# A change to a kernel

A Trainium2 kernel in raw Bass. Each change is traced through the code before it is run; then its result is given, and at the end why.

## The inputs

From the reference program:

~~~python
D_MODEL = 1024
BATCH = 1
SEQ = 256
DEPTH = 2
GRID_W = 64
CTX_LEN = 256
BLOCK = 128
ROPE_BASE = 10000.0
EPS = 1e-6
NEG_INF = -1e30
DA_HEADS = 4
DA_DIM = 32
DA_VDIM = 2 * DA_DIM
HY_WIDTH = 256
HY_SHORT = 3
HY_BANDS = 16
HY_EMB = 1 + 2 * HY_BANDS
HY_FF = 64
HY_SHIFT = 0.05
HY_FAST_DECAY = 0.3
HY_SLOW_DECAY = 1.5
HY_TARGET = 1e-2
WA_HEADS = 4
WA_KV_HEADS = 2
WA_GROUP = WA_HEADS // WA_KV_HEADS
WA_DIM = 64
WINDOW = 128
CF_WIDTH = 256
CF_TAPS = 31
N_BRANCH = 4
BRANCH_W = 256
N_GROUPS = 4
EXP_PER_GROUP = 4
N_EXPERTS = N_GROUPS * EXP_PER_GROUP
TOP_K = 2
D_EXPERT = 512
MOE_BLOCK = 256
OFF_A = 0
W_A = 4 * DA_HEADS * DA_DIM + DA_HEADS * DA_VDIM
OFF_B = OFF_A + W_A
W_B = 3 * HY_WIDTH
OFF_C = OFF_B + W_B
W_C = (WA_HEADS + 2 * WA_KV_HEADS) * WA_DIM
OFF_D = OFF_C + W_C
W_D = 2 * CF_WIDTH
OFF_G = OFF_D + W_D
D_IN = OFF_G + N_BRANCH * D_MODEL
kernel_name = 'hybrid_diffusion_trunk'
~~~

The reference program's inputs, by name, type and shape:

~~~text
x: float32 [1, 256, 1024]
c: float32 [1, 1024]
ctx: float32 [1, 256, 1024]
c_ctx: float32 [1024]
w_mod: float32 [2, 1024, 6144]
b_mod: float32 [2, 6144]
norm1_g: float32 [2, 1024]
norm2_g: float32 [2, 1024]
w_in: float32 [2, 1024, 6656]
b_gate: float32 [2, 4096]
da_qn: float32 [2, 32]
da_kn: float32 [2, 32]
da_lam: float32 [2, 4, 32]
da_subln: float32 [2, 64]
hy_conv_w: float32 [2, 3, 768]
hy_conv_b: float32 [2, 768]
hf_w1: float32 [2, 33, 64]
hf_b1: float32 [2, 64]
hf_w2: float32 [2, 64, 64]
hf_b2: float32 [2, 64]
hf_w3: float32 [2, 64, 64]
hf_b3: float32 [2, 64]
hf_w4: float32 [2, 64, 512]
hf_freq: float32 [2, 64]
hy_bias: float32 [2, 256]
wa_qn: float32 [2, 64]
wa_kn: float32 [2, 64]
wa_sink: float32 [2, 4]
cf_dw_w: float32 [2, 31, 256]
cf_dw_b: float32 [2, 256]
cf_ln_g: float32 [2, 256]
cf_ln_b: float32 [2, 256]
w_branch: float32 [2, 4, 256, 1024]
w_out: float32 [2, 1024, 1024]
w_rg: float32 [2, 1024, 4]
b_rg: float32 [2, 4]
w_re: float32 [2, 1024, 16]
b_re: float32 [2, 16]
w1: float32 [2, 16, 1024, 512]
w3: float32 [2, 16, 1024, 512]
w2: float32 [2, 16, 512, 1024]
~~~

## The kernel

This version passes the check below. Parts that the changes do not touch are left out, as marked.

~~~python
import math
from contextlib import ExitStack
import concourse.bass as bass
from concourse import mybir
import numpy as np
ALU = mybir.AluOpType
ACT = mybir.ActivationFunctionType
AX = mybir.AxisListType
F32 = mybir.dt.float32
I32 = mybir.dt.int32
U32 = mybir.dt.uint32
P = 128
D = 1024
KD = D // P
DEPTH = 2
SEQ = 256
TILES = 4
# ... lines 18 to 20 left out
PAIRS = NE // 2
# ... lines 22 to 24 left out
BRANCHES = (3, 1, 0, 2)
# ... lines 26 to 44 left out
def constants():
# ... lines 46 to 93 left out
    before = (i[:, None] < i[None]) / 256.0
# ... lines 95 to 99 left out
    parts = dict(ident=np.eye(P), feat=featT, win=tiles(win2), mean=np.full((P, P), 1 / 256), dft=tiles(dft),
                 idft=tiles(idft), mask=mask.reshape(P, -1),
                 cosa=ca, sina=sa, cosc=cc, sinc=sc, rank=rank, before=before, expert=expert, token=token, slot=slot, heads=heads)
    at, off = {}, 0
    for n, a in parts.items():
        at[n] = (off, a.shape[1])
        off += a.shape[1]
    return np.concatenate(list(parts.values()), 1).astype(np.float32), at
# ... lines 108 to 112 left out
def with_side(l):
    return live(l) == TILES
def room(l):
    return HALF + (SIDE if with_side(l) else 0)
# ... lines 117 to 121 left out
TURN = {m: i for i, m in enumerate(MATRICES)}
LAST_W2 = [("w2", PAIRS - 1, two) for two in range(2)]
SIDE_AT = P * PAIRS
MORE_AT = SIDE_AT + HALF * PAIRS
MORE_MAX = max(more_blocks(l) for l in range(DEPTH)) * NE * P
# ... lines 127 to 129 left out
def spread(main, side):
    out, n = [], 0
    for i, g in enumerate(main):
# ... lines 133 to 138 left out
def settled(groups):
    groups, i = list(groups), 1
# ... lines 141 to 162 left out
def filter_groups(l):
    net = [[("T", ("hf", l, n)), ("V", ("hfarg", l, n)), ("S", ("hfsin", l, n))] for n in (1, 2, 3)]
# ... lines 165 to 168 left out
def norm_steps(l, n, tiles):
    out = [("S", ("sq", l, n, t)) for t in tiles]
    out += [("V", ("rstd", l, n, tiles[0], tiles[-1] + 1))]
    out += [("V", ("scale", l, n, t)) for t in tiles]
    return out
def modulated_half(l, n, half):
    out = [("V", ("modfin", l, n, half))]
    for k in range(4 * half, 4 * half + 4):
        out += [("T", ("hT", l, n, k)), ("V" if k % 2 else "S", ("hTout", l, n, k))]
    return out
def modulated_steps(l, n):
    return modulated_half(l, n, 0) + modulated_half(l, n, 1)
# ... lines 181 to 195 stand in the diff
def layer_order(l):
    tt = live(l)
    mods = [mod_steps(l, [c]) for c in range(4, 12)]
    pads = [("V", ("pads", l)), ("S", ("lamexp", l)), ("V", ("lam", l))]
    if l == 0:
        net, spectrum = filter_groups(l)
# ... lines 202 to 281 left out
    half = len(units) // 2
# ... lines 283 to 290 left out
    for t in range(tt):
        for hf in range(2):
            o += [("T", ("wo", l, t, hf))]
            if t == hf == 0 and spectrum:
                o += spectrum[0]
            if t == tt - 1 and hf == 1:
                o += [("S", ("sq", l, 2, u)) for u in range(t)] + [("V", ("rstd", l, 2, 0, t))]
            o += [("V", ("xup", l, t, hf))]
# ... lines 299 to 303 left out
    for t in range(tt):
        for hf in range(2):
            o += [("T", ("hb", l, t, hf)), ("S", ("hbout", l, t, hf))]
# ... lines 307 to 309 left out
    if not with_side(l):
        o += [("V", ("firstrows", l))]
    o += [("T", ("list", l)), ("V", ("list", l))]
    if with_side(l):
        o += [("V", ("sideslots", l)), ("T", ("sidelist", l)), ("V", ("sidelist", l))]
    o += [("V", ("weights1", l)), ("S", ("rexp", l)), ("V", ("weights2", l))]
    if not with_side(l):
# ... lines 317 to 323 stand in the diff
    if l + 1 < DEPTH:
        return o + boundary_steps(l)
    for t in range(tt):
        for hf in range(2):
            o += [("V", ("mixgate", l, t, hf))]
            o += [("V", ("xhalf", l, t, hf))]
    return o
def chunks_of(name):
    kind, l, rest = name[0], name[1], name[2:]
    if kind == "mod":
        return [("wmod", l, rest[0])]
    if kind in ("zD", "zDrest", "zAq", "zAk", "zC"):
# ... lines 336 to 344 left out
    if kind == "experts":
# ... lines 346 to 349 left out
COUNT = {e: {n: i + 1 for i, n in enumerate(STEPS[e])} for e in "TVSP"}
def plan_ring():
    last = {c: n for n in STEPS["T"] for c in chunks_of(n)}
    chunks = list(dict.fromkeys(c for n in STEPS["T"] for c in chunks_of(n)))
# ... lines 354 to 357 left out
    held, places, before = [None] * RING, [], []
    freed = {"w1": -0.3, "w3": -0.2, "w2": -0.1}
    for i, c in enumerate(chunks):
# ... lines 361 to 368 left out
CHUNK_AT = {name: i for i, (name, _) in enumerate(CHUNKS)}
def loads_before(i):
    return sum(PAIRS if CHUNKS[j][0][0] in ("w1", "w3", "w2") else 1
               for j in range(i) if PLACE[j] == PLACE[i])
def readers(name):
    kind, l, rest = name[0], name[1], name[2:]
    one = {"mod": ("S", "modrow"), "modT": ("V", "modcol"),
           "zB": ("S", "zBout"), "hf": ("V", "hfarg"), "hf4": ("V", "hfwin"), "fnorm": ("V", "fnorms"),
           "fdft": ("S", "fdftout"), "lnmean": ("V", "xc"), "lnvar": ("V", "lnv"), "vxT": ("S", "vxTout"),
           "dft": ("S", "dftout"), "idft": ("V", "hyout"), "gate": ("S", "gtanh"), "br": ("V", "gmul"),
           "zAq": ("S", "zAqout"), "zAk": ("S", "zAkout"), "zC": ("S", "zCout"),
# ... lines 380 to 386 stand in the diff
    if kind == "modB":
        return [(spreader(rest[0]), ("modgate", l, *rest))]
    if kind == "yA":
        return [("S", ("ysqA", l, *rest))]
    if kind == "hTpair":
        return [("V" if rest[0] % 2 else "S", ("hTpairout", l, *rest))]
    if kind == "hT":
        return [("V" if rest[1] % 2 else "S", ("hTout", l, *rest))]
    if kind in ("zD", "zDrest"):
        return [("S" if rest[0] >= 2 else "V", ("zDout", l, *rest))]
    if kind in ("sA", "sC"):
        return [("S", ("ex" + kind[1], l, *rest[:2]))]
    if kind == "experts":
        return [("V", ("experts", l)), ("S", ("experts", l))]
    raise KeyError(kind)
def plan_banks():
    bank, earlier, last_in, held, at = {}, {}, {}, set(), 0
# ... lines 404 to 409 left out
        while at in held:
            at = (at + 1) % BANKS
        bank[name], earlier[name] = at, last_in.get(at)
# ... lines 413 to 415 left out
        at = (at + 1) % BANKS
# ... lines 417 to 422 left out
def check_order():
    at = {s: i for i, s in enumerate(ORDER)}
# ... lines 425 to 428 left out
def build_trunk(nc, xin, ccol, const, cols, rows, hfw, wr, wmod, win, wbr, wout, w1, w3, w2, out):
    with ExitStack() as ctx:
# ... lines 431 to 434 left out
        x = sb("x", [P, TILES, D])
        hT = sb("hT", [P, KD, 512])
# ... lines 437 to 443 left out
        wide = sb("wide", [P, 4 * D])
# ... lines 445 to 478 left out
        n_ = sb("n_", [P, 5240])
        def part(t, at, *shape):
            size = int(np.prod(shape))
            ap = t[:, at:at + size]
            if len(shape) == 2:
                return ap.rearrange("p (a b) -> p a b", a=shape[0])
            if len(shape) == 3:
                return ap.rearrange("p (a b c) -> p a b c", a=shape[0], b=shape[1])
            return ap
# ... lines 488 to 495 left out
        hf = part(m, 4096, 2, 512)
# ... lines 497 to 500 left out
        sq = part(m, 5120, 2, 512)
        zc = part(m, 6152, TILES, 512)
        qktc = part(m, 8200, 3, 512)
        rt = part(n_, 4608, 2, 256)
        gbc = part(m, 0, 2, D)
        xg = part(m, 2048, D)
# ... lines 507 to 511 left out
        ysb = part(m, 6144, D)
# ... lines 513 to 522 left out
        pw = part(m, 7872, 2, TILES)
# ... lines 524 to 539 left out
        block_token = part(m, 7721, 3)
        mixing = part(m, 1024, 2, P)
        ud = part(n_, 0, 2, 2, 286)
        cv = part(n_, 1144, 2, 512)
        thd = part(n_, 2168, 2, 512)
        sqd = part(n_, 3192, 2, 512)
# ... lines 546 to 552 stand in the diff
        zero = sb("zero", [P, (MORE_AT + MORE_MAX) // P])
        y2 = hT[:, :, :].rearrange("p k n -> p (k n)").rearrange("p (t d) -> p t d", t=4)
        xn = wide[:, :].rearrange("p (t d) -> p t d", t=4)
        acc = wide[:, :].rearrange("p (k n) -> p k n", k=KD)
        ps = ctx.enter_context(nc.psum_tensor("ps", [P, BANKS, 512], F32))
        h2_dram = nc.dram_tensor("h2_scratch", (TILES * P, D), F32, kind="Internal").ap()
        y_dram = nc.dram_tensor("y_scratch", (MORE_AT + MORE_MAX, D), F32, kind="Internal").ap()
        list_dram = nc.dram_tensor("list_scratch", (MORE_AT + MORE_MAX, 1), U32, kind="Internal").ap()
        weight_dram = nc.dram_tensor("weight_scratch", (MORE_AT + MORE_MAX, 1), F32, kind="Internal").ap()
        def c(name, cols_=None):
            at, n = CONST_AT[name]
            return con[:, at:at + n]
        ident = c("ident")
# ... lines 566 to 573 left out
        def bank(name):
            return ps[:, bank_of(name), :]
        tensor_done, vector_done, scalar_done, pool_done = (
            sem("tensor_done"), sem("vector_done"), sem("scalar_done"), sem("pool_done"))
# ... lines 578 to 591 left out
        waited = sem("waited")
# ... lines 593 to 613 left out
        y_mixed = sem("y_mixed")
        half_mixed = sem("half_mixed")
# ... lines 616 to 632 left out
        y_gathered = [sem(f"y_gathered{t}") for t in range(TILES)]
# ... lines 634 to 642 left out
        done_of = {"T": tensor_done, "V": vector_done, "S": scalar_done, "P": pool_done}
        def tensor(*name):
            return COUNT["T"][name]
        def vector(*name):
            return COUNT["V"][name]
# ... lines 648 to 655 left out
        odd_at = {"w1": n_[:, 0:WCH], "w3": hT[:, :, :].rearrange("p k n -> p (k n)"), "w2": wide[:, :]}
# ... lines 657 to 659 left out
        early = {
# ... lines 661 to 666 left out
            ("w3", 1): [(row[:, 0:512].unsqueeze(1), "branches"), (part(n_, 4096, 1, 512), "branches"), (spare[:, :, :], "branches"),
                        (part(n_, 4608, 1, 512), "router"), (wrt[:, :, :, :].rearrange("p l k n -> p (l k n)").unsqueeze(1), "router"),
# ... lines 669 to 695 left out
        def last_reader(w, l):
            if with_side(l):
# ... lines 698 to 701 left out
        def _(sp):
# ... lines 703 to 736 left out
            for i, (name, _) in enumerate(CHUNKS):
                if BEFORE[i] is not None:
                    old, last = CHUNKS[BEFORE[i]]
                    if old[0] in experts_weights:
                        counted = PAIRS if with_side(old[1]) else (old[1] + 1) * PAIRS
# ... lines 742 to 746 left out
                if name[0] in experts_weights:
# ... lines 748 to 761 left out
                    if l:
                        sp.wait_ge(scalar_done, scalar("sq", l, 2, live(l) - 1))
                        load_early(("w1", 1), ("w1", 1, 1), "norm")
                    sp.wait_ge(tensor_done, tensor("hb", l, live(l) - 1, 1))
                    if with_side(l):
                        sp.wait_ge(side_gathered, 16)
                    sp.dma_start(odd_at["w3"], w3[l, 1]).then_inc(odd_landed["w3"], 16)
                    if not with_side(l):
                        load_early(("w3", 1), ("w3", 1, 1), "router")
                    sp.wait_ge(h2_stored, 16 * (live(l) + l * live(0)))
                    if not with_side(l):
                        sp.wait_ge(tokens_turned, base + 1)
                    sp.dma_start(odd_at["w2"], w2[l, 1]).then_inc(odd_landed["w2"], 16)
                    if not with_side(l):
# ... lines 776 to 796 left out
                    with sp.If(count > room(l)):
                        sp.wait_ge(last_reader("w2", l), base + PAIRS)
                        with sp.Fori(0, more_blocks(l)) as b:
                            with sp.Fori(0, NE) as e:
# ... lines 801 to 804 left out
                                if with_side(l):
                                    rows_at = y_dram[MORE_AT:MORE_AT + more_blocks(l) * NE * P, :].rearrange(
# ... lines 807 to 811 left out
                if name == ("win", 1, 0):
                    sp.wait_ge(y_gathered[live(0) - 1], 32)
# ... lines 814 to 831 left out
            for t in range(2):
                for half in range(2):
                    at = slice(half * 512, half * 512 + 512)
# ... lines 835 to 838 left out
        def _(pe):
# ... lines 840 to 846 left out
            for n, name in enumerate(STEPS["T"]):
                kind, l, rest = name[0], name[1], name[2:]
                W = 128 * live(l)
# ... lines 850 to 864 left out
                elif kind == "modT":
                    pe.wait_ge(scalar_done, scalar("modrow", l, *rest))
                    for j in range(4):
                        last = pe.transpose(b[:, j * P:(j + 1) * P], mr[:, rest[0] % 2, j * P:(j + 1) * P], ident)
                    last.then_inc(tensor_done, 1)
                elif kind == "modB":
                    ch, v = rest
                    pe.wait_ge(vector_done, vector("modcol", l, ch))
                    for k in range(4):
                        gate = mod[:, l, ch // 2, ch % 2 * 4 + k, v:v + 1]
                        last = pe.transpose(b[:, k * P:(k + 1) * P], gate.broadcast_to([P, P]), ident)
                    last.then_inc(tensor_done, 1)
                elif kind == "hT":
# ... lines 878 to 894 left out
                elif kind in ("zD", "zDrest", "zB", "gate"):
# ... lines 896 to 913 left out
                    for k in range(k0, k1):
                        last = pe.matmul(b[:, 0:W], w[:, k, jj * P:(jj + 1) * P], hT[:, k, 0:W],
                                         start=(k == 0), stop=(k == KD - 1))
                    last.then_inc(tensor_done, 1)
                elif kind in ("zAq", "zAk", "zC"):
# ... lines 919 to 926 left out
                    for k in range(KD):
                        last = pe.matmul(b[:, 0:wid], hT[:, k, t * P:(t + 1) * P], w[:, k, 0:wid],
                                         start=(k == 0), stop=(k == KD - 1))
                    last.then_inc(tensor_done, 1)
                elif kind == "hf":
# ... lines 932 to 977 left out
                elif kind == "vxT":
                    (i,) = rest
                    pe.wait_ge(vector_done, vector("vx", l))
                    for s in range(streams(l)):
                        for cch in range(2):
                            at = s * 256 + cch * P
                            last = pe.transpose(b[:, at:at + P], hu[:, 4 + cch, s, i * P:(i + 1) * P], ident)
# ... lines 985 to 1002 left out
                elif kind == "br":
# ... lines 1004 to 1013 left out
                    w = chunk(("wbr", l, bi))[:, 0:2 * D].rearrange("p (k n) -> p k n", k=2)
# ... lines 1015 to 1018 left out
                elif kind == "qkTA":
                    (t,) = rest
                    pe.wait_ge(vector_done, vector("ropeA", l, t))
                    for j in range(0 if t < live(l) else 2, 4):
                        last = pe.transpose(b[:, j * P:(j + 1) * P], za[:, t, j * P:(j + 1) * P], ident)
                    last.then_inc(tensor_done, 1)
                elif kind == "qkTC":
                    (t,) = rest
                    pe.wait_ge(vector_done, vector("ropeC", l, t, 1 if t < live(l) else 0))
                    for j in range(3 if t < live(l) else 1):
                        at = 0 if j == 0 else 256 + (j - 1) * P
                        last = pe.transpose(b[:, j * P:(j + 1) * P], zc[:, t, at:at + P], ident)
                    last.then_inc(tensor_done, 1)
                elif kind == "sA":
# ... lines 1033 to 1035 left out
                    r = slice(64 * (h % 2) + 32 * i, 64 * (h % 2) + 32 * i + 32)
# ... lines 1037 to 1039 left out
                elif kind == "sC":
# ... lines 1041 to 1043 left out
                    r = slice(64 * (h // 2), 64 * (h // 2) + 64)
# ... lines 1045 to 1047 left out
                elif kind in ("pTA", "pTC"):
                    t, h = rest
                    pe.wait_ge(vector_done, vector("p" + kind[2], l, t, h))
                    for k in range(4 if t < 2 else 2):
                        last = pe.transpose(b[:, k * P:(k + 1) * P], ee[unit_of(kind[2], t, h) % 3][:, 0, k * P:(k + 1) * P], ident)
# ... lines 1053 to 1072 left out
                elif kind == "yR":
                    (t,) = rest
                    pe.wait_ge(vector_done, vector("yrA", l, t))
                    for j in range(2):
                        last = pe.transpose(b[:, j * P:(j + 1) * P], ynq[:, j * P:(j + 1) * P], ident)
# ... lines 1078 to 1089 left out
                    last.then_inc(tensor_done, 1)
                elif kind == "wo":
                    t, half = rest
                    use(("wout", l, half))
                    pe.wait_ge(pool_done, pool("gadd", l, 2, KD - 1))
                    w = chunk3(("wout", l, half))
# ... lines 1096 to 1109 stand in the diff
                    pe.wait_ge(vector_done, vector("hTout", l, 2, KD - 1))
                    for k in range(KD):
                        g = 32 * (k % 4)
                        last = pe.matmul(b[g:g + 32, 0:W], wrt[:, l, k, :], hT[:, k, 0:W],
                                         start=(k < 4), stop=(k >= 4), skip_group_check=True)
                    last.then_inc(tensor_done, 1)
                elif kind == "lgT":
                    pe.wait_ge(scalar_done, scalar("lgrow", l))
                    for t in range(live(l)):
                        last = pe.transpose(b[:, t * P:(t + 1) * P], mr[:, 0, t * P:(t + 1) * P], ident)
                    last.then_inc(tensor_done, 1)
                elif kind == "hb":
                    t, half = rest
                    for j in range(4):
                        last = pe.transpose(b[:, j * P:(j + 1) * P], hT[:, 4 * half + j, t * P:(t + 1) * P], ident)
# ... lines 1125 to 1136 left out
                elif kind == "list":
                    pe.wait_ge(vector_done, vector("slots", l))
                    choices = [(q, t) for q in range(2) for t in range(live(l))]
                    for i, (q, t) in enumerate(choices):
# ... lines 1141 to 1143 left out
                elif kind == "sidelist":
                    pe.wait_ge(vector_done, vector("sideslots", l))
                    choices = [(q, t) for q in range(2) for t in range(live(l))]
                    for i, (q, t) in enumerate(choices):
# ... lines 1148 to 1151 left out
                elif kind == "experts":
# ... lines 1153 to 1156 left out
                    side = with_side(l)
# ... lines 1158 to 1180 left out
                    def turn_tokens():
                        for k in range(KD):
                            last = pe.transpose(ps[:, k // 4, (k % 4) * P:(k % 4 + 1) * P], xg[:, k * P:(k + 1) * P], ident)
                        last.then_inc(tokens_turned, 1)
                    def turn_side():
                        for k in range(KD):
                            last = pe.transpose(ps[:, 7, k * HALF:(k + 1) * HALF], side_x[:, k * P:(k + 1) * P],
                                                ident[0:HALF, 0:HALF])
# ... lines 1189 to 1197 left out
                    def four_quarters(bnk, left, quarters):
                        for k in range(4):
                            for g, (weights, k0, rows_, cols_) in enumerate(quarters):
                                last = pe.matmul(ps[SIDE * g:SIDE * (g + 1), bnk, :], left[:, k0 + k, rows_:rows_ + SIDE],
# ... lines 1202 to 1204 left out
                    def split_k(even, odd):
                        whole = slice(0, FE)
                        return [(even, 0, 0, whole), (odd, 0, SIDE, whole), (even, 4, 0, whole), (odd, 4, SIDE, whole)]
                    def mix_block(first, last_, signal=True):
                        for t in range(live(l)):
                            for half in range(2):
# ... lines 1211 to 1213 left out
                                if last_ and signal and (t, half) != (live(l) - 1, 1):
                                    last.then_inc(half_mixed, 1)
                        return last
                    def mix(e):
# ... lines 1218 to 1220 left out
                        mix_block(e == 0, e == PAIRS - 1).then_inc(y_mixed, 1)
                    def gate_and_up(e):
# ... lines 1223 to 1237 left out
                        if not side and e:
                            mix(e - 1)
# ... lines 1240 to 1247 left out
                    def turn_u(e):
                        pe.wait_ge(u_ready, base + e + 1)
                        for f in range(4):
                            last = pe.transpose(ps[:, u_bank, f * P:(f + 1) * P], inner[:, f * P:(f + 1) * P], ident)
                        last.then_inc(u_turned, 1)
                    def turn_side_u(e):
                        pe.wait_ge(side_u_ready, e + 1)
                        for f in range(4):
                            last = pe.transpose(ps[:, 2, f * HALF:(f + 1) * HALF], side_u[:, f * P:(f + 1) * P],
                                                ident[0:HALF, 0:HALF])
                        last.then_inc(side_u_turned, 1)
                    def down(e, more):
# ... lines 1260 to 1272 left out
                        if side:
# ... lines 1274 to 1276 left out
                            low, high = slice(0, FE), slice(FE, D)
                            four_quarters(7, side_uT, [(wd, 0, 0, low), (wd2, 0, SIDE, low), (wd, 0, 0, high),
                                                       (wd2, 0, SIDE, high)]).then_inc(side_down_done, 1)
                    def pair(e, more):
# ... lines 1281 to 1295 left out
                    else:
# ... lines 1297 to 1299 left out
                        for k in range(KD):
                            for t in range(live(l)):
                                last = pe.matmul(ps[:, k // 4, (k % 4) * P:(k % 4 + 1) * P], xn[:, t, k * P:(k + 1) * P],
# ... lines 1303 to 1307 left out
                        for i, (q, t) in enumerate(choices):
# ... lines 1309 to 1312 left out
                    for e in range(PAIRS):
                        pair(e, e < PAIRS - 1)
# ... lines 1315 to 1318 left out
                    else:
                        mix(PAIRS - 1)
                        pe.wait_ge(y_mixed, PAIRS)
                    count = assignments(pe, l)
                    with pe.If(count > room(l)):
                        with pe.Fori(0, more_blocks(l) * NE) as n_block:
                            pe.wait_ge(more_gathered[l], n_block * 16 + 16)
                            for k in range(KD):
                                last = pe.transpose(ps[:, k // 4, (k % 4) * P:(k % 4 + 1) * P], xg[:, k * P:(k + 1) * P], ident)
# ... lines 1328 to 1335 left out
                            for f in range(4):
                                last = pe.transpose(ps[:, u_bank, f * P:(f + 1) * P], inner[:, f * P:(f + 1) * P], ident)
# ... lines 1338 to 1354 left out
        def _(act):
            act.wait_ge(cond_landed, 16)
            for n, name in enumerate(STEPS["S"]):
                kind, l, rest = name[0], name[1], name[2:]
                W = 128 * live(l)
# ... lines 1360 to 1376 left out
                elif kind == "sq":
                    nn, t = rest
                    squares = xn[:, t, :]
# ... lines 1380 to 1382 left out
                    elif l:
                        act.wait_ge(vector_done, vector("xup2", l - 1, t))
# ... lines 1385 to 1388 left out
                elif kind == "hTout":
                    nn, k = rest
                    act.wait_ge(tensor_done, tensor("hT", l, *rest))
                    act.wait_ge(vector_done, vector("modfin", l, nn, k // 4))
                    for s in range(2 if nn == 1 else streams(l)):
                        h = slice(256 * s, 256 * s + 256)
                        last = act.activation(hT[:, k, h], bank(("hT", l, *rest))[:, h], ACT.Identity,
                                              bias=mod[:, l, 3 * nn - 3, k, s:s + 1], scale=amp[:, k, s:s + 1])
                    last.then_inc(scalar_done, 1)
                elif kind == "hTpairout":
# ... lines 1399 to 1402 left out
                    for half in range(2):
                        k = 2 * k2 + half
                        last = act.activation(hT[:, k, 256 * s_:256 * s_ + 256], b[:, half * 256:half * 256 + 256], ACT.Identity,
# ... lines 1406 to 1425 left out
                elif kind == "hfsq":
                    (i,) = rest
                    act.wait_ge(vector_done, vector("hfwin", l, i))
                    last = act.activation(hf2[:, i, :], hf[:, i, :], ACT.Square)
# ... lines 1430 to 1535 left out
                elif kind == "modgate":
# ... lines 1537 to 1539 left out
                    last = act.activation(gbc[:, st, (ch % 2) * 512:(ch % 2 + 1) * 512], bank(("modB", l, ch, st)), ACT.Copy)
# ... lines 1541 to 1547 left out
                elif kind == "hbout":
                    t, half = rest
                    act.wait_ge(tensor_done, tensor("hb", l, t, half))
                    last = act.activation(xn[:, t, half * 512:(half + 1) * 512], bank(("hb", l, t, half)), ACT.Copy)
                    last.then_inc(scalar_done, 1)
                elif kind == "hstore":
# ... lines 1554 to 1557 left out
                    act.dma_start(h2_dram[t * P:(t + 1) * P, :], xn[:, t, :]).then_inc(h2_stored, 16)
                    act.nop().then_inc(scalar_done, 1)
                elif kind == "experts":
                    base = l * PAIRS
                    side = with_side(l)
                    rows_of = y_dram[0:SIDE_AT, :].rearrange("(e p) d -> e p d", p=P)
                    side_rows_of = y_dram[SIDE_AT:MORE_AT, :].rearrange("(e p) d -> e p d", p=HALF)
# ... lines 1565 to 1588 left out
                    def result(e):
                        act.wait_ge(down_high, base + e + 1)
                        if not side:
                            act.wait_ge(y_stored, base * 16)
                            if not isinstance(e, int) or e:
                                act.wait_ge(y_mixed, e)
                            act.activation(ysb[:, 512:D], ps[:, 3, :], ACT.Copy).then_inc(y_high, 1)
# ... lines 1596 to 1598 left out
                        act.activation(ysb[:, 512:D], ps[:, 6, :], ACT.Copy).then_inc(y_high, 1)
# ... lines 1600 to 1602 left out
                        if side:
                            act.wait_ge(side_y_ready, e + 1)
                            act.dma_start(side_rows_of[e, :, 0:FE], side_y[0:HALF, :]).then_inc(side_y_stored, 16)
                            act.dma_start(side_rows_of[e, :, FE:D], side_y[HALF:P, :]).then_inc(side_y_stored, 16)
                    def pair(e, more):
# ... lines 1608 to 1615 left out
                    pair(0, True)
                    with act.Fori(1, PAIRS - 1) as e:
                        pair(e, True)
                    pair(PAIRS - 1, False)
# ... lines 1620 to 1630 left out
        def _(gp):
# ... lines 1632 to 1635 left out
            for n, name in enumerate(STEPS["P"]):
                kind, l, rest = name[0], name[1], name[2:]
                W = 128 * live(l)
# ... lines 1639 to 1646 left out
                elif kind == "sqA":
# ... lines 1648 to 1652 left out
                    last = nc.gpsimd.tensor_tensor(sq[:, t % 2, lo:512], za[:, t, lo:512], za[:, t, lo:512], ALU.mult)
                    last.then_inc(pool_done, 1)
                elif kind == "sqC":
# ... lines 1656 to 1658 left out
                    last = nc.gpsimd.tensor_tensor(sq[:, t % 2, 0:128], zc[:, t, 0:128], zc[:, t, 0:128], ALU.mult)
                    if t < live(l):
                        last = nc.gpsimd.tensor_tensor(sq[:, t % 2, 256:512], zc[:, t, 256:512], zc[:, t, 256:512], ALU.mult)
                    last.then_inc(pool_done, 1)
                elif kind == "experts":
                    tt = live(l)
                    base = l * PAIRS
                    side = with_side(l)
                    gp.wait_ge(h2_stored, 16 * (tt + l * live(0)))
                    gp.wait_ge(vector_done, vector("list", l))
                    for e in range(0 if side else 1, PAIRS):
                        if e:
                            gp.wait_ge(tokens_turned, base + e)
                        gp.indirect_dma_start(out=xg, out_offset=None, in_=h2_dram,
# ... lines 1673 to 1678 left out
                        else:
                            gp.wait_ge(vector_done, vector("sidelist", l))
                        gp.indirect_dma_start(out=side_x, out_offset=None, in_=h2_dram,
                                              in_offset=bass.IndirectOffsetOnAxis(
                                                  ap=lst[0:HALF, PAIRS + e:PAIRS + e + 1], axis=0))\
                          .then_inc(side_gathered, 16)
                    gp.wait_ge(tokens_turned, base + PAIRS)
                    if side:
                        gp.wait_ge(y_stored, 16 * (base + PAIRS))
                        gp.wait_ge(side_y_stored, 32 * PAIRS)
                    def gather_y(rows_):
                        gp.wait_ge(scalar_done, scalar("experts", l))
                        gp.wait_ge(tensor_done, tensor("experts", l))
                        for t in range(tt):
                            for q, dst in enumerate((xn, y2)):
                                at = (2 + q) * TILES + t
                                gp.indirect_dma_start(out=dst[:, t, :], out_offset=None, in_=y_dram[0:rows_, :],
                                                      in_offset=bass.IndirectOffsetOnAxis(ap=idx[:, at:at + 1], axis=0))\
                                  .then_inc(y_gathered[t], 16)
                    count = assignments(gp, l)
                    more = more_blocks(l)
                    with gp.If(count > room(l)):
                        gp.wait_ge(list_cleared, 32)
                        for q in range(2):
                            for t in range(tt):
                                gp.indirect_dma_start(
                                    out=list_dram,
                                    out_offset=bass.IndirectOffsetOnAxis(ap=idx[:, q * TILES + t:q * TILES + t + 1], axis=0),
                                    in_=tok[:, t:t + 1], in_offset=None).then_inc(list_scattered[l], 16)
                                if not side:
                                    gp.indirect_dma_start(
                                        out=weight_dram,
                                        out_offset=bass.IndirectOffsetOnAxis(ap=idx[:, q * TILES + t:q * TILES + t + 1], axis=0),
                                        in_=pw[:, q, t:t + 1], in_offset=None).then_inc(list_scattered[l], 16)
# ... lines 1713 to 1716 left out
                        with gp.Fori(0, more) as b:
# ... lines 1718 to 1724 left out
                            with gp.Fori(0, NE) as e:
# ... lines 1726 to 1731 left out
                                gp.indirect_dma_start(out=xg, out_offset=None, in_=h2_dram,
# ... lines 1733 to 1746 left out
        def _(v):
            links = [0]
            def link(ins):
                links[0] += 1
                ins.then_inc(vector_chain, 1)
                v.wait_ge(vector_chain, links[0])
# ... lines 1753 to 1762 left out
            def rope(zt, rs, l, t, parts, d, cosn, sinn):
                for k, (lo, hi, g0, gain) in enumerate(parts):
# ... lines 1765 to 1806 left out
            for n, name in enumerate(STEPS["V"]):
                kind, l, rest = name[0], name[1], name[2:]
                tt = live(l)
                W = 128 * tt
                if n:
                    v.wait_ge(vector_done, n)
                if kind == "pads":
                    if l:
                        v.wait_ge(tensor_done, tensor("experts", l - 1))
                        v.wait_ge(pool_done, pool("experts", l - 1))
# ... lines 1817 to 1822 left out
                    link(v.memset(n_[:, 0:1144], 0.0))
# ... lines 1824 to 1845 left out
                elif kind == "modgate":
                    ch, s = rest
                    v.wait_ge(tensor_done, tensor("modB", l, ch, s))
                    last = v.tensor_copy(gbc[:, s, (ch % 2) * 512:(ch % 2 + 1) * 512], bank(("modB", l, ch, s)))
                    last.then_inc(vector_done, 1)
                elif kind == "modfin":
                    nn, half = rest
                    ks, at = slice(4 * half, 4 * half + 4), (C_N1, C_N2)[nn - 1] + 4 * half
# ... lines 1854 to 1857 left out
                elif kind == "rstd":
                    nn, t0, t1 = rest
                    v.wait_ge(scalar_done, scalar("sq", l, nn, t1 - 1))
                    link(v.tensor_scalar(small[:, 1, t0:t1], ss[:, t0:t1], 1.0 / D, EPS, ALU.mult, ALU.add))
                    last = rsqrt(small[:, 0, t0:t1], small[:, 1, t0:t1], small[:, 2, t0:t1], True)
                    last.then_inc(vector_done, 1)
                elif kind == "scale":
                    nn, t = rest
                    last = v.tensor_scalar(scales[:, t, :], ident, small[:, 0, t:t + 1], None, ALU.mult)
                    last.then_inc(vector_done, 1)
                elif kind == "hTpairout":
# ... lines 1869 to 1871 left out
                    for half in range(2):
                        k = 2 * k2 + half
                        last = v.tensor_scalar(hT[:, k, 256 * s_:256 * s_ + 256], b[:, half * 256:half * 256 + 256],
                                               amp[:, k, s_:s_ + 1], mod[:, l, 0, k, s_:s_ + 1], ALU.mult, ALU.add)
                    last.then_inc(vector_done, 1)
                elif kind == "hTout":
                    nn, k = rest
                    v.wait_ge(tensor_done, tensor("hT", l, *rest))
                    for s in range(2 if nn == 1 else streams(l)):
                        h = slice(256 * s, 256 * s + 256)
                        last = v.tensor_scalar(hT[:, k, h], bank(("hT", l, *rest))[:, h], amp[:, k, s:s + 1],
# ... lines 1883 to 1926 left out
                elif kind == "hfarg":
                    (i,) = rest
                    v.wait_ge(tensor_done, tensor("hf", l, i))
                    a, kk = hfarg[0:64, :], hfk[0:64, :]
                    link(v.tensor_scalar(a, bank(("hf", l, i))[0:64, 0:256], col[0:64, l, C_HF + i - 1:C_HF + i],
# ... lines 1932 to 1938 left out
                elif kind == "hfwin":
# ... lines 1940 to 1942 left out
                    last = v.tensor_tensor(hf[:, i, :], bank(("hf4", l, i)), win_c[:, i, :], ALU.mult)
                    last.then_inc(vector_done, 1)
                elif kind == "fnorms":
# ... lines 1946 to 1948 left out
                    for i in range(2):
                        v.tensor_tensor(sides[:, i, 0:256], hf[:, i, 0:256], hf[:, i, 256:512], ALU.add)
                        last = v.tensor_tensor(sides[:, i, 256:512], hf[:, i, 0:256], hf[:, i, 256:512], ALU.subtract)
# ... lines 1952 to 2002 left out
                elif kind == "gmul":
# ... lines 2004 to 2007 left out
                    dst = acc[:, j, 0:W] if bi == BRANCHES[0] else gtmp[:, g % 2, 0:W]
                    if g >= 2 and ("gadd", *gm[g - 2][1:]) in COUNT["P"]:
                        v.wait_ge(pool_done, pool("gadd", *gm[g - 2][1:]))
                    last = v.scalar_tensor_tensor(out=dst, in0=gth[:, g % 2, 0:W], scalar=1.0,
                                                  in1=bank(("br", l, bi, j))[:, 0:W], op0=ALU.add, op1=ALU.mult)
                    last.then_inc(vector_done, 1)
                elif kind == "ssA":
# ... lines 2015 to 2017 left out
                    last = v.tensor_reduce(ssa[:, t, lo // 32:16], sq[:, t % 2, lo:512].rearrange("p (g d) -> p g d", d=32),
                                           AX.X, ALU.add)
                    last.then_inc(vector_done, 1)
                elif kind == "ssC":
                    (t,) = rest
                    v.wait_ge(pool_done, pool("sqC", l, t))
                    last = v.tensor_reduce(ssc[:, t, 0:2], sq[:, t % 2, 0:128].rearrange("p (g d) -> p g d", d=64), AX.X, ALU.add)
                    if t < tt:
                        last = v.tensor_reduce(ssc[:, t, 2:6], sq[:, t % 2, 256:512].rearrange("p (g d) -> p g d", d=64),
# ... lines 2027 to 2104 left out
                elif kind == "xup":
# ... lines 2106 to 2108 left out
                    link(v.scalar_tensor_tensor(out=gtmp[:, half, :], in0=bank(("wo", l, t, half)), scalar=0.5,
                                                in1=gbc[:, t // 2, half * 512:(half + 1) * 512], op0=ALU.mult, op1=ALU.mult))
# ... lines 2111 to 2146 left out
                elif kind == "slots":
# ... lines 2148 to 2158 left out
                    last = one_hot_ranks(l, slice(0, P), 0, HALF)
# ... lines 2160 to 2169 left out
                elif kind == "sideslots":
                    last = one_hot_ranks(l, slice(P, P + HALF), HALF, SIDE)
                    last.then_inc(vector_done, 1)
                elif kind == "list":
                    v.wait_ge(tensor_done, tensor("list", l))
                    of = bank(("list", l))[:, 0:NE].rearrange("p (e two) -> p two e", two=2)
# ... lines 2176 to 2179 left out
                elif kind == "weighted":
                    pk = pick[:, :, 0:tt * NE].rearrange("p q (t e) -> p q t e", e=NE)
                    for q in range(2):
                        last = v.tensor_tensor(weight_of[:, q, 0:tt * NE].rearrange("p (t e) -> p t e", e=NE), pk[:, q],
                                               pw[:, q, 0:tt].unsqueeze(2).broadcast_to([P, tt, NE]), ALU.mult)
                    last.then_inc(vector_done, 1)
                elif kind == "sidelist":
                    v.wait_ge(tensor_done, tensor("sidelist", l))
                    of = bank(("sidelist", l))[:, 0:NE].rearrange("p (e two) -> p two e", two=2)
# ... lines 2189 to 2198 left out
                elif kind == "weights2":
# ... lines 2200 to 2206 left out
                    link(v.scalar_tensor_tensor(out=pw[:, 0, 0:tt], in0=p2, scalar=0.5, in1=total, op0=ALU.mult, op1=ALU.mult))
                    last = v.tensor_tensor(pw[:, 1, 0:tt], pw[:, 0, 0:tt], rtmp[:, 9, 0:tt], ALU.mult)
                    last.then_inc(vector_done, 1)
                elif kind == "rows":
# ... lines 2211 to 2223 left out
                    ends = [(HALF, SIDE, SIDE_AT - HALF)] if with_side(l) else []
                    for end, rows_, start in ends + [(room(l), P, MORE_AT - room(l))]:
                        link(v.tensor_scalar(st, ex, float(rows_ - per_expert), float(start - at), ALU.mult, ALU.add))
# ... lines 2227 to 2229 left out
                        per_expert, at = rows_, start
# ... lines 2231 to 2235 left out
                elif kind == "experts":
                    base = l * PAIRS
                    side = with_side(l)
# ... lines 2239 to 2269 left out
                    def result(e):
                        v.wait_ge(down_low, base + e + 1)
                        if not side:
                            v.wait_ge(y_stored, base * 16)
                            if e:
                                v.wait_ge(y_mixed, e)
# ... lines 2276 to 2280 left out
                    def mixing_of(e):
                        if e:
                            v.wait_ge(y_mixed, e)
# ... lines 2284 to 2295 left out
                    def pair(e, more):
# ... lines 2297 to 2321 left out
                    pair(0, True)
                    if side:
                        with v.Fori(1, PAIRS - 1) as e:
                            pair(e, True)
                    else:
                        for e in range(1, PAIRS - 1):
                            pair(e, True)
                    pair(PAIRS - 1, False)
                    count = assignments(v, l)
                    steps = 4 if side else 5
                    with v.If(count > room(l)):
                        if side:
                            v.wait_ge(y_stored, 16 * (base + PAIRS))
                        else:
                            v.wait_ge(y_mixed, PAIRS)
# ... lines 2337 to 2350 left out
                            v.wait_ge(more_tensor[l], n_block * steps + 3)
                            v.tensor_copy(uT, ps[:, 4 if side else 2, :].rearrange("p (f n) -> p f n", n=P))\
                             .then_inc(more_vector[l], 1)
                            v.wait_ge(more_tensor[l], n_block * steps + 4)
                            results = ps[:, 5:7, :] if side else ps[:, 2:4, :]
                            v.tensor_copy(ysb.rearrange("p (a n) -> p a n", a=2), results).then_inc(more_vector[l], 1)
# ... lines 2357 to 2379 stand in the diff
                elif kind == "xhalf":
                    t, half = rest
                    at = slice(half * 512, half * 512 + 512)
                    last = v.tensor_tensor(x[:, t, at], x[:, t, at], xn[:, t, at], ALU.add)
                    last.then_inc(vector_done, 1)
                elif kind == "xup2":
                    (t,) = rest
                    last = v.tensor_tensor(x[:, t, :], x[:, t, :], xn[:, t, :], ALU.add)
# ... lines 2388 to 2390 left out
def kernel(**inputs):
# ... lines 2392 to 2395 left out
    I = {k: _np.asarray(v) for k, v in inputs.items()}
# ... lines 2397 to 2403 left out
    arrays["xin"] = tok.reshape(TILES, P, D).transpose(1, 0, 2)
# ... lines 2405 to 2416 left out
    wbr = _np.zeros((DEPTH, 4, P, 2 * D), _np.float32)
    wout = _np.zeros((DEPTH, 2, P, WCH), _np.float32)
    for l in range(DEPTH):
# ... lines 2420 to 2434 left out
        for k, nme in enumerate(("hf_b1", "hf_b2", "hf_b3", "hf_freq")):
# ... lines 2436 to 2455 left out
        for i, piece in enumerate((wd, wb[:, 0:512], wb[:, 512:768], wq, wk, wc)):
# ... lines 2457 to 2471 left out
    arrays["w2"] = I["w2"].reshape(DEPTH, NE, 4, P, D).transpose(0, 1, 3, 2, 4).reshape(DEPTH, NE, P, WCH)
# ... lines 2473 to 2476 left out
    args["out"] = nc.dram_tensor("out", (SEQ, D), F32, kind="ExternalOutput").ap()
    build_trunk(nc, **args)
    r = _run(nc, [arrays], core_ids=[0])
    return r.results[0]["out"].reshape(1, SEQ, D)
~~~

## The check

Each version is built for the chip and then run in the instruction-level simulator with its race detector on. The run must end, and the outputs must be finite and agree with the reference within bounds. A version can fail by a data race, a semaphore race, a deadlock, NaN or inf, wrong values, a read of memory that it has not written, or a refusal by the build. The simulator fills memory that was never written with NaN and refuses most reads of bytes that still belong to an earlier tile.

## Change 1, to the kernel above

~~~diff
--- before.py
+++ after.py
@@ -181,15 +181,13 @@
 def turned_pairs(l, s):
     return [[("T", ("hTpair", l, k, s)), ("V" if k % 2 else "S", ("hTpairout", l, k, s))] for k in range(KD // 2)]
 def boundary_steps(l):
-    mixes = [[("T", ("mix", l, t, hf)), ("V", ("mixgate", l, t, hf))] for t in range(TILES) for hf in range(2)]
-    o = mixes[0] + mixes[1] + [("V", ("xup2", l, 0)), ("S", ("sq", l + 1, 1, 0))]
-    o += mixes[2] + mixes[3] + [("V", ("xup2", l, 1)), ("S", ("sq", l + 1, 1, 1))]
-    o += mixes[4] + [g[0] for g in mixes[5:]]
+    def updated(t):
+        return [("V", ("mixrows", l, t)), ("V", ("xup2", l, t)), ("S", ("sq", l + 1, 1, t))]
+    o = updated(0) + updated(1)
     o += [("V", ("modfin", l + 1, 1, half)) for half in range(2)] + [("V", ("rstd", l + 1, 1, 0, 2))]
     o += [("V", ("scale", l + 1, 1, t)) for t in range(2)]
-    for pair, mix in zip(turned_pairs(l + 1, 0), mixes[5:] + [[]]):
-        o += mix[1:] + pair
-    return o + [("V", ("xup2", l, t)) for t in (2, 3)] + [("S", ("sq", l + 1, 1, t)) for t in (2, 3)]
+    o += [g for pair in turned_pairs(l + 1, 0) for g in pair]
+    return o + updated(2) + updated(3)
 def context_steps(l):
     o = [("V", ("rstd", l, 1, 2, 4))] + [("V", ("scale", l, 1, t)) for t in (2, 3)]
     return o + [g for pair in turned_pairs(l, 1) for g in pair]
@@ -317,7 +315,6 @@
         o += [("V", ("weighted", l))]
     o += [("V", ("rows", l))]
     o += [("T", ("experts", l)), ("S", ("experts", l)), ("V", ("experts", l)), ("P", ("experts", l))]
-    o += [("V", ("diag", l))] if with_side(l) else []
     if l + 1 < DEPTH:
         one, two = mod_steps(l + 1, [4]), mod_steps(l + 1, [5])
         o += one[:2] + two[:2] + one[2:] + two[2:]
@@ -380,7 +377,7 @@
            "qkTA": ("S", "qkToutA"), "qkTC": ("S", "qkToutC"), "pTA": ("S", "pToutA"), "pTC": ("S", "pToutC"),
            "yM": ("V", "yrA"), "yR": ("V", "ynA"), "yC": ("S", "yToutC"),
            "wo": ("V", "xup"), "lg": ("S", "lgrow"), "lgT": ("V", "lgout"), "hb": ("S", "hbout"), "rank": ("V", "list"),
-           "mix": ("V", "mixgate"), "list": ("V", "list"), "sidelist": ("V", "sidelist")}
+           "list": ("V", "list"), "sidelist": ("V", "sidelist")}
     if kind in one:
         e, k = one[kind]
         return [(e, (k, l, *rest))]
@@ -546,7 +543,6 @@
         rsd = part(n_, 4216, 2, 512)
         ee = [part(n_, 0, 2, 512), part(n_, 1024, 2, 512), sq]
         pt = part(n_, 2048, 4, 512)
-        diag = part(n_, 2048, 2 * TILES, P)
         scales = part(n_, 4608, TILES, P)
         yn = part(n_, 4096, 256)
         ynq = part(n_, 4352, 256)
@@ -1096,14 +1092,6 @@
                     for k in range(KD):
                         last = pe.matmul(b, acc[:, k, t * P:(t + 1) * P], w[:, k, :], start=(k == 0), stop=(k == KD - 1))
                     last.then_inc(tensor_done, 1)
-                elif kind == "mix":
-                    t, half = rest
-                    pe.wait_ge(vector_done, vector("diag", l))
-                    pe.wait_ge(y_gathered[t], 32 * (l + 1))
-                    at = slice(half * 512, half * 512 + 512)
-                    pe.matmul(b, diag[:, t, :], xn[:, t, at], start=True, stop=False)
-                    last = pe.matmul(b, diag[:, TILES + t, :], y2[:, t, at], start=False, stop=True)
-                    last.then_inc(tensor_done, 1)
                 elif kind == "lg":
                     pe.wait_ge(router_landed, 16)
                     pe.wait_ge(scalar_done, scalar("hTout", l, 2, KD - 2))
@@ -2357,23 +2345,21 @@
                         if not side:
                             v.wait_ge(tensor_done, tensor("experts", l))
                     v.nop().then_inc(vector_done, 1)
-                elif kind == "diag":
-                    v.wait_ge(tensor_done, tensor("experts", l))
-                    for q in range(2):
-                        for t in range(tt):
-                            last = v.tensor_scalar(diag[:, q * TILES + t, :], ident, pw[:, q, t:t + 1], None, ALU.mult)
+                elif kind == "mixrows":
+                    (t,) = rest
+                    v.wait_ge(y_gathered[t], 32 * (l + 1))
+                    link(v.tensor_scalar(xn[:, t, :], xn[:, t, :], pw[:, 0, t:t + 1], None, ALU.mult))
+                    link(v.scalar_tensor_tensor(out=xn[:, t, :], in0=y2[:, t, :], scalar=pw[:, 1, t:t + 1], in1=xn[:, t, :],
+                                                op0=ALU.mult, op1=ALU.add))
+                    last = v.tensor_tensor(xn[:, t, :], xn[:, t, :], gbc[:, t // 2, :], ALU.mult)
                     last.then_inc(vector_done, 1)
                 elif kind == "mixgate":
                     t, half = rest
-                    if with_side(l):
-                        v.wait_ge(tensor_done, tensor("mix", l, t, half))
-                        mixed = bank(("mix", l, t, half))
+                    if (t, half) == (tt - 1, 1):
+                        v.wait_ge(y_mixed, PAIRS)
                     else:
-                        if (t, half) == (tt - 1, 1):
-                            v.wait_ge(y_mixed, PAIRS)
-                        else:
-                            v.wait_ge(half_mixed, 2 * t + half + 1)
-                        mixed = ps[:, 4 + 2 * t + half, :]
+                        v.wait_ge(half_mixed, 2 * t + half + 1)
+                    mixed = ps[:, 4 + 2 * t + half, :]
                     at = slice(half * 512, half * 512 + 512)
                     last = v.tensor_tensor(xn[:, t, at], mixed, gbc[:, t // 2, at], ALU.mult)
                     last.then_inc(vector_done, 1)
~~~

### Trace

1. Hunks in order.
 - `boundary_steps`: the T `mix` and V `mixgate` steps give way to V `mixrows(l, t)`. Tiles 0 and 1 are updated first, then come the four `hTpair` steps of stream 0, then tiles 2 and 3.
 - `layer_order`: V `diag` is dropped.
 - `readers`: the `mix` entry is dropped; with the T `mix` steps gone, fewer names rotate through the PSUM banks.
 - `diag` view of `n_` (2048 to 3072): removed.
 - PE `mix`: removed, with its waits on `diag` and on `y_gathered[t]`.
 - V: `diag` becomes `mixrows`, which touches `xn`, `y2`, `pw`, `gbc` and `y_gathered[t]`. `mixgate` keeps only the branch without side blocks.

2. Who runs the new steps? `if l + 1 < DEPTH: return o + boundary_steps(l)` holds for l = 0 only. The retained `x[...]` path of layer 1 still uses `mixgate` with `half_mixed`, values 1 to 2·tt-1, and `y_mixed` for the last half. In layer 0 no `mixgate` remains, so dropping its `with_side` branch matches, given that `y2` gathers and four tiles belong to layer 0.

3. `mixrows` operands. `xn[:, t, :]` and `y2[:, t, :]` are [128, 1024] in SBUF; `pw[:, q, t:t+1]` is a [P, 1] scalar; `gbc[:, t // 2, :]` is [128, 1024], as `gbc = part(m, 0, 2, D)`. All start at partition 0, so the quadrant rule for two SBUF inputs is met. The output of the second instruction is exactly its in1, element for element, and the first two instructions are closed with `link`, which waits on `vector_chain`. The next step is held by `v.wait_ge(vector_done, n)`. The in-engine chain is sound.

4. Is the gathered data present for `mixrows(0, t)`? Each t gets two DMAs, q = 0 into `xn` and q = 1 into `y2`, each `.then_inc(y_gathered[t], 16)`. The wait is `32 * (l + 1)` = 32, the full total of both, so neither can be missing. `gather_y` itself waits for `scalar("experts", l)` and `tensor("experts", l)`. This also carries any ScalarE write into `gbc` that lies before the experts step through to V.

5. Could the lost `diag` wait on `tensor("experts")` matter for V? `y_gathered` is issued only after that same wait, so the first V read is ordered behind it. For tiles 0 and 1 this closes.

6. `xn` as scratch: `sq` uses `squares = xn[:, t, :]` and waits `vector("xup2", l - 1, t)`. The new order is `mixrows`, `xup2`, `sq` for each t, so ScalarE overwrites `xn` only after V has read it.

7. Now the lifetime of `y2`. The code has `y2 = hT[:, :, :].rearrange("p k n -> p (k n)").rearrange("p (t d) -> p t d", t=4)`. `hT` is [P, 8, 512], so flat element k·512 + n. Tile t of `y2` covers t·1024 to t·1024+1023, which is `hT[:, 2t:2t+2, :]`. Tile 0 is k = 0, 1; tile 1 is k = 2, 3; tile 2 is k = 4, 5; tile 3 is k = 6, 7.

8. What do the pair steps write? `hTpairout` does, for half 0 and 1, `k = 2 * k2 + half` and writes `hT[:, k, 256 * s_:256 * s_ + 256]`. With s_ = 0:
 - k2 = 0 (S): flat 0..255 and 512..767, inside `y2` tile 0.
 - k2 = 1 (V): flat 1024..1279 and 1536..1791, inside tile 1.
 - k2 = 2 (S): flat 2048..2303 and 2560..2815, inside tile 2.
 - k2 = 3 (V): flat 3072..3327 and 3584..3839, inside tile 3.

9. Are tiles 0 and 1 dead by then? V `mixrows(0)` and `mixrows(1)` come before `modfin` and `scale` for layer 1, which feed the amplitudes and diagonals used by the pair steps. `rstd` also waits for `sq` of tile 1, itself behind `xup2(0, 1)`. The first two pairs overwrite consumed bytes.

10. Are tiles 2 and 3 dead? The new list is `updated(0) + updated(1)`, norm, all four pairs, then `updated(2) + updated(3)`. So `mixrows(0, 2)` reads `y2[:, 2, :]` after the k2 = 2 slot in the order, and `mixrows(0, 3)` reads `y2[:, 3, :]` after V has itself written k2 = 3. The old list put all T `mix` steps, `mixes[5:]` included, before the first `hTpair` on PE, so every `y2` read came before any overwrite.

11. Does anything order the gather of `y2[:, 2]` against the S write of k2 = 2? The removed PE block held `pe.wait_ge(y_gathered[t], 32 * (l + 1))` for t = 0..3 ahead of `hTpair`. Now V waits for `y_gathered[0]` and `[1]` only before the pairs. The printed SP wait on `y_gathered[live(0) - 1]` sits under `name == ("win", 1, 0)`, a weight that the projections use after the pairs, not the transposes. The Trainium skill's DMA page says that DMAs on one engine or queue are not ordered and that only the completion semaphore orders them, so `y_gathered[1]` at 32 says nothing of tile 2. The gather into `hT[:, 4:6, :]` and the ScalarE write there are unordered. The same holds for the tile 3 gather and V's k2 = 3 write.

12. Does anything order V's read in `mixrows(0, 2)` behind S's k2 = 2 write? `mixrows` waits only for `y_gathered[2]`. The preceding V step, k2 = 3, needs `hTpair(3)` on PE; with eight banks and four pair steps, its bank is not the one that k2 = 2 reads. The opening lines of `hTpairout` are left out, but a wait there for the new name `mixrows` would have had to appear in the diff, and S's later `sq` waits for `xup2(0, 2)`, the wrong side. This is a second unordered pair, S write against V read.

13. Values: on any schedule V overwrites part of `y2[:, 3]` before `mixrows(0, 3)` reads it, unless the gather lands afterwards and instead destroys `hT`. Either way finite wrong numbers reach x or the projections.

14. Remaining places: `pw` at `m` 7872 lies under `zc` tile 3 (7688 to 8199), but layer 1's `zCout` on S follows `sq(1, 1, 3)`, which waits for `xup2(0, 3)`. Removing `diag` only frees space.

15. Weighing: reusing `hT` while `y2` tiles 2 and 3 are still arriving or unread gives accesses that no semaphore orders, on every schedule. The race detector meets these during the run, before outputs are compared; the wrong values rank second. The forecast is a data race on `hT`/`y2`.

Verdict before the run: it fails with a data race (chance of passing: 3 in 100).

### Result

The version failed with a data race.

~~~text
RaceCondition: Single-core race (core 0)
WRITE(hT) without proper synchronization with prior op WRITE(hT) that updates y_gathered2 to 32, but this WRITE only waited on y_gathered2 >= 0. The prior op is SDMA packets on SWDGE queue 0 (qPoolDynamic) engines 0,1,2,3,4,5,6,7,8,9,10,11,12,13,14,15 (#23 on engine 0).
Prior Instruction I-7669 :  PL DMACopy out=[dt.float32@hT_set+2048:[[4096, 128], [1, 1024]]] in=[dt.float32@y_scratch_set:[[1024, 1536], [1, 1024]], dt.uint32@m_set+7926:[[9736, 128], [1, 1]], R[Pool_last_index_7667]] queue=qPoolDynamic mode=Copy oob_is_err=True cce_op=AluOpType.bypass single_packet=False ant_dge_precooked=False  update:S[y_gathered2]+=16
Current Instruction I-6798 : ACT Activation wait:S[vector_done]>=228 out=[dt.float32@hT_set+2048:[[4096, 128], [1, 256]]] in=[dt.float32@ps_set+3584:[[4096, 128], [1, 256]], dt.float32@mod_set+104:[[192, 128], [1, 1]], dt.float32@amp_set+8:[[16, 128], [1, 1]], 0] func=ActivationFunctionType.Identity 
~~~

## Trying a fix

Step 11 found it: gather I-7669 into `y2` tile 2 (`hT` +2048, `y_gathered2`) against I-6798, ScalarE's k2 = 2 `hTpairout`. Steps 10 and 12 add unread tiles. `mixrows` 2 and 3 must precede `modfin`, whose `vector_done` count then covers both gathers and reads.

~~~diff
--- before.py
+++ after.py
@@ -184,9 +184,9 @@
     def updated(t):
         return [("V", ("mixrows", l, t)), ("V", ("xup2", l, t)), ("S", ("sq", l + 1, 1, t))]
-    o = updated(0) + updated(1)
+    o = updated(0) + updated(1) + [("V", ("mixrows", l, t)) for t in (2, 3)]
     o += [("V", ("modfin", l + 1, 1, half)) for half in range(2)] + [("V", ("rstd", l + 1, 1, 0, 2))]
     o += [("V", ("scale", l + 1, 1, t)) for t in range(2)]
     o += [g for pair in turned_pairs(l + 1, 0) for g in pair]
-    return o + updated(2) + updated(3)
+    return o + [("V", ("xup2", l, t)) for t in (2, 3)] + [("S", ("sq", l + 1, 1, t)) for t in (2, 3)]
 def context_steps(l):
     o = [("V", ("rstd", l, 1, 2, 4))] + [("V", ("scale", l, 1, t)) for t in (2, 3)]
~~~

VectorE now waits for `y_gathered` 2 and 3 and finishes reading `y2` before `modfin`, `rstd` and `scale`, on which the pair steps likely wait. Results for tiles 2 and 3 stay in `xn` until `xup2`, and `sq` still follows that. No gather depends on the moved steps, so no cycle appears. The remaining risk is a left-out wait or a bank plan shifted by the missing `mix` names; a pass is likely. Chance of passing: 88 in 100.

The patched version passed the check.

The run confirms that both gathers and the reads of `y2` tiles 2 and 3 now come before the pair steps; the patched version was not run on a chip. The fault is cured and VectorE still does the mixing. ScalarE's side rests on left-out `hTpairout` waits. The norm and the first two pairs now also come after these gathers, which neither needs. So `mixrows` 2 and 3 need not precede `modfin`, as the try had it: a wait for `mixrows` in `hTpairout`, with `mixrows` 2 and 3 just ahead of their own pairs, would be narrower.

## Why change 1 failed

The rule is the one from the Trainium skill's DMA page: the full count on the semaphore, here 32 for a tile's two gathers, shows that their data landed; an intermediate value does not. Before the change, PE's `mix` steps for all four tiles, each with its own wait, stood ahead of the first `hTpair`.

A chip would be harmed: V's own k2 = 3 write comes before `mixrows(0, 3)` reads those bytes, so a gather landed earlier is corrupted (not run).

The trace in hindsight. The forecast of a data race was right. Steps 7, 8 and 11 decided it and hold. Step 12 rested partly on left-out `hTpairout` lines and an unprinted bank count; the message's row stride of 4096 in `ps`, at 512 per bank, gives eight. Its ScalarE write against V read, and step 11's tile 3 pair, follow from the order but were not reported. The patched version closes these too, as `mixrows` 2 and 3 come before the pairs.

To carry over. When a reordering moves the consumers of a gathered buffer past writers of an aliased view, recompute the alias tile by tile. Then find, for each tile, which removed wait or moved step kept those writers behind its gather and its reads, and what does so now.
